# Two-layer trunk: state-space mixer, feed-forward, dilated attention, feed-forward

A Trainium2 kernel in Tile, and a series of changes to it. Each change is traced through the code, then its result is given.

The kernel streams packed weight tiles through `wpool`, splits each half into a high and a low `F32R` part, and multiplies them with activations split the same way, accumulating in four `acc` banks of PSUM. After each unit of matmuls an evacuation generator is appended to one of three `Background` queues. `step` advances the queues by one part each while the metered debts of VectorE and ScalarE are low or the step is free, and `need` advances them until a named key is in `bg.done`. A queue runs its generators in the order in which they were added, each to its end, and the order of emission decides which value of a tile a read sees. Working tiles come from the tags `slot` (28), `tmp` (6), `wide` (4) and `bg` (4); Tile adds the semaphores and the slot waits.

## The inputs

The reference program's inputs, by name, type and shape:

~~~text
x: float32 [1, 256, 2048]
mix_norm: float32 [2, 2048]
ffn_norm: float32 [2, 2048]
ssm_w_in: float32 [1, 2048, 10304]
ssm_conv_w: float32 [1, 4, 6144]
ssm_conv_b: float32 [1, 6144]
ssm_dt_bias: float32 [1, 64]
ssm_a_log: float32 [1, 64]
ssm_d: float32 [1, 64]
ssm_norm: float32 [1, 4096]
ssm_w_out: float32 [1, 4096, 2048]
attn_w_qkv: float32 [1, 2048, 9216]
attn_q_norm: float32 [1, 3, 128]
attn_k_norm: float32 [1, 3, 128]
attn_w_out: float32 [1, 1024, 2048]
ffn_w_gate: float32 [2, 2048, 5632]
ffn_w_up: float32 [2, 2048, 5632]
ffn_w_down: float32 [2, 5632, 2048]
~~~

## The kernel

This version passes the check below.

~~~python
import math
from collections import deque
from contextlib import ExitStack
import numpy as np
import concourse.bass as bass
import concourse.tile as tile
from concourse import mybir
from concourse._compat import with_exitstack
F32 = mybir.dt.float32
F32R = mybir.dt.float32r
AF = mybir.ActivationFunctionType
OP = mybir.AluOpType
AX = mybir.AxisListType
P = 128
S = 256
DM = 2048
DI = 4096
NG = 8
DFF = 5632
NEG = -1.0e30
EPS = 1e-6
class Metered:
    def __init__(self, engine, fixed, rate):
        self.engine, self.fixed, self.rate, self.used = engine, fixed, rate, 0.0
    def __getattr__(self, op):
        call = getattr(self.engine, op)
        def issue(out, *args, **kw):
            self.used += self.fixed + math.prod(out.shape[1:]) / self.rate * (6 if op == "reciprocal" else 1)
            return call(out, *args, **kw)
        return issue
class Background:
    SHARE = 1.3, 1.4
    def __init__(self, n, meters):
        self.queues = [deque() for _ in range(n)]
        self.done = set()
        self.meters = meters
        self.debt = [0.0] * len(meters)
    def add(self, q, gen):
        self.queues[q].append(gen)
    def advance(self, q):
        before = [m.used for m in self.meters]
        while q:
            try:
                next(q[0])
                break
            except StopIteration:
                q.popleft()
        self.debt = [d + m.used - b for d, m, b in zip(self.debt, self.meters, before)]
    def step(self, free=False):
        self.debt = [max(d - s, -1.4) for d, s in zip(self.debt, self.SHARE)]
        for q in self.queues:
            if free or all(d < 0.75 * s for d, s in zip(self.debt, self.SHARE)):
                self.advance(q)
    def need(self, key):
        while key not in self.done:
            assert any(self.queues), key
            for q in self.queues:
                self.advance(q)
    def drain(self):
        while any(self.queues):
            self.step()
@with_exitstack
def trunk_kernel(
    ctx: ExitStack, tc: tile.TileContext,
    x, vectors, weights, q_norm, k_norm, c_mats, c_rope, c_mask, out,
):
    nc = tc.nc
    G, T = nc.gpsimd, nc.tensor
    V, A = Metered(nc.vector, 0.1, 960.0), Metered(nc.scalar, 0.1, 1200.0)
    consts = ctx.enter_context(tc.tile_pool(name="consts", bufs=1))
    wpool = ctx.enter_context(tc.tile_pool(name="wpool", bufs=3))
    slots = ctx.enter_context(tc.tile_pool(name="slots", bufs=28))
    small = ctx.enter_context(tc.tile_pool(name="small", bufs=6))
    dram = ctx.enter_context(tc.tile_pool(name="dram", bufs=1, space=bass.MemoryType.DRAM))
    psum = ctx.enter_context(tc.tile_pool(name="psum", bufs=4, space=bass.MemoryType.PSUM))
    ctx.enter_context(tc.manual_schedule())
    uid = [0]
    def name(s):
        uid[0] += 1
        return f"{s}_{uid[0]}"
    def slot(shape, dt=F32):
        return slots.tile(shape, dt, tag="slot", bufs=28, name=name("slot"))
    def operand():
        return slot([P, 2, 2, S], F32R)
    def store(X, k, t):
        X[k], X[k + 1] = t[:, 0], t[:, 1]
    def tmp(shape, dt=F32):
        return small.tile(shape, dt, tag="tmp", bufs=6, name=name("tmp"))
    def wide():
        return small.tile([P, 384], F32, tag="wide", bufs=4, name=name("wide"))
    def acc_bank():
        return psum.tile([P, 2, 256], F32, tag="acc", bufs=4, name=name("acc"))
    def bg_bank():
        return psum.tile([P, 512], F32, tag="bg", bufs=4, name=name("bg"))
    bg = Background(3, (V, A))
    n_tiles = weights.shape[0]
    raw_tiles, ready = {}, deque()
    state = dict(issued=0, split=0, used=0)
    AHEAD = 3
    def issue():
        j = state["issued"]
        raw_tiles[j] = wpool.tile([P, 2048], F32, tag="w", bufs=3, name=name("w"))
        nc.sync.dma_start(raw_tiles[j], weights[j])
        state["issued"] += 1
    def split():
        i = state["split"]
        while state["issued"] <= min(i // 2 + 2, n_tiles - 1):
            issue()
        t = raw_tiles[i // 2][:, (i % 2) * 1024:(i % 2 + 1) * 1024]
        h = wpool.tile([P, 1024], F32R, tag="wh", bufs=4, name=name("wh"))
        l = wpool.tile([P, 1024], F32R, tag="wl", bufs=4, name=name("wl"))
        A.copy(h, t)
        V.tensor_tensor(l, t, h.bitcast(F32), OP.subtract)
        if i % 2:
            del raw_tiles[i // 2]
        ready.append((h, l))
        state["split"] += 1
    def next_half(cols):
        while state["split"] <= min(state["used"] + min(AHEAD, state["used"] // 2), 2 * n_tiles - 1):
            split()
        state["used"] += 1
        return (t.rearrange("p (k c) -> p k c", c=cols) for t in ready.popleft())
    xt = consts.tile([P, 16, S], F32, name="xres")
    cm = consts.tile([P, 256], F32, name="cm")
    tri2 = slot([P, P])
    vec = consts.tile([P, 370], F32, name="vec")
    nc.sync.dma_start(vec[:, 0:96], vectors[:, 0:96])
    for j in range(2):
        raw_tiles[j] = wpool.tile([P, 2048], F32, tag="w", bufs=3, name=name("w"))
        for h in range(2):
            k = 8 * j + 4 * h
            nc.sync.dma_start(xt[:, k:k + 4, :], x[:, k:k + 4, :])
            nc.sync.dma_start(raw_tiles[j][:, h * 1024:(h + 1) * 1024], weights[j, :, h * 1024:(h + 1) * 1024])
        state["issued"] += 1
    nc.sync.dma_start(vec[:, 96:370], vectors[:, 96:370])
    nc.sync.dma_start(cm, c_mats[:, 0:256])
    nc.sync.dma_start(tri2, c_mats[:, 256:384])
    ident, tri = cm[:, 0:128], cm[:, 128:256]
    gains, cwb, dsk, hpar = vec[:, 0:96], vec[:, 96:336], vec[:, 336:368], vec[:, 368:370]
    mhalf = consts.tile([P, 8], F32, name="mhalf")
    G.memset(mhalf, -0.5)
    ones = consts.tile([P, P], F32, name="ones")
    G.memset(ones, 1.0)
    rstd = consts.tile([P, 2], F32, name="rstd")
    rb = consts.tile([P, S], F32, name="rb")
    ssq = rb
    dtn = consts.tile([P, 2, 64], F32, name="dtn")
    bias3 = consts.tile([P, 3, 64], F32, name="bias3")
    acum = dram.tile([64, S], F32, name="acum")
    units = [0]
    busy = deque()
    def begin_unit(banks):
        while sum(n for _, n in busy) + banks > 4:
            bg.need(("evac", busy.popleft()[0]))
        u = units[0]
        busy.append((u, banks))
        units[0] += 1
        return u
    def n_unit(X, xkey, evac):
        u = begin_unit(2)
        ps = [acc_bank().rearrange("p a b -> p (a b)") for _ in range(2)]
        for k0 in range(0, 16, 2):
            h, l = next_half(512)
            bg.need((xkey, k0 // 2))
            for tb in range(2):
                for k in (k0, k0 + 1):
                    xh, xl = (X[k][:, j, tb * P:(tb + 1) * P] for j in range(2))
                    T.matmul(ps[tb], xh, h[:, k % 2, :], start=(k == 0), stop=False)
                    T.matmul(ps[tb], xh, l[:, k % 2, :], start=False, stop=False)
                    T.matmul(ps[tb], xl, h[:, k % 2, :], start=False, stop=(k == 15))
            bg.step()
        bg.add(0, evac(ps, u))
    def t_units(order, ncols, nk, X, xkey, evacs, q=0):
        nm = ncols // P
        us = [begin_unit((nm + 1) // 2) for _ in evacs]
        kk = 1024 // ncols
        pss = [[acc_bank() for _ in range((nm + 1) // 2)] for _ in evacs]
        for j, ks in order:
            for k0 in ks[::kk]:
                h, l = next_half(ncols)
                for k in range(k0, k0 + kk):
                    bg.need((xkey, k // 2))
                    xh, xl = (X[k][:, i, :] for i in range(2))
                    for m in range(nm):
                        o = pss[j][m // 2][:, m % 2, :]
                        wh, wl = (w[:, k % kk, m * P:(m + 1) * P] for w in (h, l))
                        T.matmul(o, wh, xh, start=(k == 0 and m % 2 == 0), stop=False, skip_group_check=True)
                        T.matmul(o, wh, xl, start=False, stop=False, skip_group_check=True)
                        T.matmul(o, wl, xh, start=False, stop=(k == nk - 1), skip_group_check=True)
                bg.step(units[0] == 1)
                if k0 + kk == nk:
                    bg.add(q, evacs[j](pss[j], us[j]))
    def t_unit(ncols, X, xkey, evac, q=0):
        t_units([(0, range(16))], ncols, 16, X, xkey, [evac], q)
    def p_unit(nk, X, xkey, evac):
        u = begin_unit(2)
        ps = [acc_bank() for _ in range(2)]
        for k0 in range(0, nk, 4):
            h, l = next_half(256)
            ks = range(k0, k0 + 4)
            for k in ks:
                bg.need((xkey, k // 2))
            for k, m in ([(k, m) for m in range(2) for k in ks] if k0 + 4 == nk else
                         [(k, m) for k in ks for m in range(2)]):
                xk = X[k]
                T.matmul(ps[m], h[:, k % 4, m * P:(m + 1) * P], xk, start=(k == 0), stop=False,
                         skip_group_check=True)
                T.matmul(ps[m][:, 0, :], l[:, k % 4, m * P:(m + 1) * P], xk[:, 0, :], start=False,
                         stop=(k == nk - 1), skip_group_check=True)
            bg.step()
        bg.add(0, evac(ps, u))
    XT = {}
    def squares(pair):
        sq = tmp([P, 2, S])
        A.activation(sq, xt[:, 2 * pair:2 * pair + 2, :], AF.Square)
        G.tensor_tensor(sq[:, 0, :], sq[:, 0, :], sq[:, 1, :], OP.add)
        pending.append((pair, sq))
    pending = deque()
    def add_squares():
        while pending:
            pair, sq = pending.popleft()
            if pair == 0:
                V.tensor_copy(ssq, sq[:, 0, :])
            else:
                V.tensor_tensor(ssq, ssq, sq[:, 0, :], OP.add)
    def gained(pair, gcol):
        t = operand()
        for i in range(2):
            k = 2 * pair + i
            gn = gains[:, gcol + k:gcol + k + 1]
            A.activation(t[:, i, 0, :], xt[:, k, :], AF.Copy, scale=gn)
            V.scalar_tensor_tensor(t[:, i, 1, :], xt[:, k, :], gn, t[:, i, 0, :].bitcast(F32), OP.mult, OP.subtract)
        store(XT, 2 * pair, t)
        bg.done.add(("XT", pair))
    def token_rstd(sums, rs, scale, eps):
        sp = bg_bank()
        for tb in range(2):
            T.matmul(sp[:, 2 * tb:2 * tb + 2], sums[:, tb * P:(tb + 1) * P], ones[:, 0:2],
                     start=(tb == 0), stop=True, skip_group_check=True)
        yield
        V.tensor_scalar(rs, sp[:, 0:4:2], scale, eps, OP.mult, OP.add)
        G.tensor_tensor(rs, rs, mhalf[:, 0:2], OP.pow)
    def spread(rs):
        dg = tmp([P, 2, P])
        for tb in range(2):
            G.tensor_scalar(dg[:, tb, :], ident, rs[:, tb:tb + 1], None, OP.mult)
        yield
        b = bg_bank()
        T.matmul(b[:, 0:256], ones, dg.rearrange("p a b -> p (a b)"), start=True, stop=True)
        yield
        return b[:, 0:256]
    def finish_norm():
        yield
        add_squares()
        yield
        yield from token_rstd(ssq, rstd, 1.0 / DM, EPS)
        yield
        b = yield from spread(rstd)
        A.copy(rb, b)
        bg.done.add("rstd")
        yield
    def clear_norm():
        bg.done -= {("XT", j) for j in range(8)} | {"rstd"}
        XT.clear()
    def after_residual(pairs, gcol):
        for pair in pairs:
            gained(pair, gcol)
            add_squares()
            squares(pair)
            yield
            if pair == 7:
                bg.add(1, finish_norm())
    def t_residual(nb, gcol):
        def gen(ps, u):
            for b in range(2):
                k = 4 * nb + 2 * b
                V.tensor_tensor(xt[:, k:k + 2, :], ps[b], xt[:, k:k + 2, :], OP.add)
            bg.done.add(("evac", u))
            yield
            yield from after_residual((2 * nb, 2 * nb + 1), gcol)
        return gen
    def p_residual(pair, gcol):
        def gen(ps, u):
            for m in range(2):
                k = 2 * pair + m
                for i in range(2):
                    V.tensor_tensor(xt[:, k, :], ps[m][:, i, :], xt[:, k, :], OP.add)
                if gcol is None:
                    nc.sync.dma_start(out[:, k, :], xt[:, k, :])
            bg.done.add(("evac", u))
            if gcol is None:
                return
            yield
            yield from after_residual((pair,), gcol)
        return gen
    def prep():
        for nb in range(4):
            for pair in (2 * nb, 2 * nb + 1):
                gained(pair, 0)
            add_squares()
            for pair in (2 * nb, 2 * nb + 1):
                squares(pair)
            yield
        yield from finish_norm()
        V.tensor_scalar(cwb, cwb, 0.5, None, OP.mult)
        A.activation(hpar[64:128, 1:2], hpar[64:128, 1:2], AF.Exp)
        V.tensor_scalar(hpar[64:128, 1:2], hpar[64:128, 1:2], -1.0, None, OP.mult)
        V.memset(hpar[0:64, 1:2], 1.0)
        bg.done.add("prep")
    def scaled(bank, n=2):
        u = tmp([P, n, S])
        V.tensor_tensor(u, bank[:, 0:n, :], rb[:, None, :].to_broadcast([P, n, S]), OP.mult)
        return u
    def dt_evac(ps, u):
        while "prep" not in bg.done:
            yield
        xb, e, r, q = (wide()[:, 0:S] for _ in range(4))
        V.tensor_tensor(xb, ps[0][:, 0, :], rb, OP.mult)
        bg.done.add(("evac", u))
        A.activation(xb, xb, AF.Identity, bias=hpar[:, 0:1])
        A.activation(e, xb, AF.Abs)
        A.activation(e, e, AF.Exp, scale=-1.0)
        yield
        V.tensor_scalar(r, e, 2.0, None, OP.add)
        V.reciprocal(r, r)
        yield
        V.tensor_tensor(e, e, r, OP.mult)
        V.tensor_tensor(r, e, e, OP.mult)
        yield
        V.tensor_scalar(q, r, 1.0 / 19, None, OP.mult)
        for j, c in enumerate((17, 15, 13, 11, 9, 7, 5, 3)):
            V.scalar_tensor_tensor(q, q, 1.0 / c, r, OP.add, OP.mult)
            if j % 2:
                yield
        V.scalar_tensor_tensor(q, q, 1.0, e, OP.add, OP.mult)
        V.tensor_scalar(xb, xb, 0.0, None, OP.max)
        V.scalar_tensor_tensor(q, q, 2.0, xb, OP.mult, OP.add)
        V.tensor_scalar(q, q, hpar[:, 1:2], None, OP.mult)
        yield
        b = bg_bank()
        for tb in range(2):
            T.transpose(b[:, tb * P:(tb + 1) * P], q[:, tb * P:(tb + 1) * P], ident)
        yield
        bv = b[:, 0:256].rearrange("p (t d h) -> p t d h", d=2, h=64)
        an = tmp([P, 2, 64])
        V.tensor_copy(dtn, bv[:, :, 0, :])
        V.tensor_copy(an, bv[:, :, 1, :])
        yield
        b1, b2 = bg_bank(), bg_bank()
        for c in range(2):
            T.matmul(b1[0:64, c * P:(c + 1) * P], an[:, c, :], tri, start=(c == 0), stop=True, skip_group_check=True)
        for j, (lhs, c) in enumerate(((tri, 0), (tri2, 0), (tri, 1))):
            T.matmul(b2[:, j * 64:(j + 1) * 64], lhs, an[:, c, :], start=(j == 0), stop=True, skip_group_check=True)
        yield
        at = tmp([P, S])
        V.tensor_copy(at[0:64, :], b1[0:64, 0:256])
        nc.gpsimd.dma_start(acum, at[0:64, :])
        for j, sc in enumerate((1.0, -1.0, 1.0)):
            A.mul(bias3[:, j, :], b2[:, j * 64:(j + 1) * 64], sc)
        yield
    def first_tap(u, dst, cts):
        for m, ct in enumerate(cts):
            A.activation(dst[:, m, :], u[:, m, :], AF.Identity, scale=cwb[:, 144 + ct:145 + ct],
                         bias=cwb[:, 192 + ct:193 + ct])
    def taps(u, dst, cts, js):
        for j in js:
            d = 3 - j
            for m, ct in enumerate(cts):
                V.scalar_tensor_tensor(dst[:, m, d:], u[:, m, :S - d], cwb[:, j * 48 + ct:j * 48 + ct + 1],
                                       dst[:, m, d:], OP.mult, OP.add)
    def half_tanh(v, scale):
        th = tmp([P, 2, S])
        A.activation(th, v, AF.Tanh, scale=scale)
        return th
    def gate(out_, th, v):
        V.scalar_tensor_tensor(out_, th, 1.0, v, OP.add, OP.mult)
    def bc_evac(g):
        def gen(ps, u):
            v = scaled(ps[0])
            bg.done.add(("evac", u))
            yield
            bc, cts = slot([P, 2, S]), (32 + g, 40 + g)
            first_tap(v, bc, cts)
            yield
            taps(v, bc, cts, (2, 1))
            yield
            taps(v, bc, cts, (0,))
            yield
            th = half_tanh(bc, 1.0)
            yield
            gate(bc, th, bc)
            BC[g] = bc
            yield
        return gen
    def x_evac(g):
        def gen(ps, u):
            xs = slot([P, 4, S])
            d0, d1 = xs[:, 0:2, :], xs[:, 2:4, :]
            c0, c1 = (4 * g, 4 * g + 1), (4 * g + 2, 4 * g + 3)
            v0 = scaled(ps[0])
            yield
            first_tap(v0, d0, c0)
            v1 = scaled(ps[1])
            bg.done.add(("evac", u))
            yield
            taps(v0, d0, c0, (2, 1))
            first_tap(v1, d1, c1)
            yield
            taps(v0, d0, c0, (0,))
            taps(v1, d1, c1, (2,))
            yield
            th = half_tanh(d0, 1.0)
            taps(v1, d1, c1, (1, 0))
            yield
            gate(d0, th, d0)
            th = half_tanh(d1, 1.0)
            yield
            gate(d1, th, d1)
            XS[g] = xs
            bg.add(2, ssd(g))
        return gen
    def z_evac(g):
        def gen(ps, u):
            sz = slot([P, 4, S])
            v0 = scaled(ps[0])
            yield
            t0 = half_tanh(v0, 0.5)
            v1 = scaled(ps[1])
            bg.done.add(("evac", u))
            yield
            gate(sz[:, 0:2, :], t0, v0)
            t1 = half_tanh(v1, 0.5)
            yield
            gate(sz[:, 2:4, :], t1, v1)
            SZ[g] = sz
        return gen
    BC, XS, SZ, Y = {}, {}, {}, {}
    def ssd(g):
        bc, xs = BC.pop(g), XS.pop(g)
        ac = {}
        def fetch(pair):
            ac[pair] = tmp([P, 2, S])
            h = 8 * g + 2 * pair
            nc.gpsimd.dma_start(ac[pair].rearrange("p a b -> p (a b)"),
                                acum[h:h + 2, :].rearrange("(o a) b -> o (a b)", o=1).to_broadcast([P, 512]))
        fetch(0)
        cb = bg_bank()
        T.matmul(cb[:, 0:256], bc[:, 0, 0:P], bc[:, 1, :], start=True, stop=True, skip_group_check=True)
        T.matmul(cb[:, 256:384], bc[:, 0, P:S], bc[:, 1, P:S], start=False, stop=True, skip_group_check=True)
        xps = [bg_bank(), bg_bank()]
        for tb in range(2):
            for ct in range(4):
                T.transpose(xps[tb][:, ct * P:(ct + 1) * P], xs[:, ct, tb * P:(tb + 1) * P], ident)
        yield
        fetch(1)
        cbs = wide()
        A.copy(cbs[:, P:S], cb[:, P:S])
        for c in (0, 256):
            V.tensor_tensor(cbs[:, c:c + P], cb[:, c:c + P], tri, OP.mult)
        xdt = slot([P, 2, 512])
        for tb in range(2):
            V.tensor_tensor(xdt[:, tb, :].rearrange("p (h c) -> p h c", c=64),
                            xps[tb].rearrange("p (h c) -> p h c", c=64),
                            dtn[:, tb, 8 * g:8 * g + 8, None].to_broadcast([P, 8, 64]), OP.mult)
        yield
        yb = [None, None]
        gates = [0]
        def gated(b):
            if gates[0] > b:
                return True
            if g not in SZ:
                return False
            sz = SZ[g] if b == 0 else SZ.pop(g)
            for i in range(2):
                p = 2 * b + i
                V.scalar_tensor_tensor(xs[:, p, :], xs[:, p, :], dsk[:, 4 * g + p:4 * g + p + 1],
                                       yb[b][:, i * S:(i + 1) * S], OP.mult, OP.add)
            G.tensor_tensor(xs[:, 2 * b:2 * b + 2, :], xs[:, 2 * b:2 * b + 2, :], sz[:, 2 * b:2 * b + 2, :], OP.mult)
            gates[0] += 1
            return True
        ms = {}
        for j in range(10):
            if 2 <= j:
                q = j - 2
                m = ms.pop(q)
                if q % 4 == 0:
                    yb[q // 4] = bg_bank()
                o = yb[q // 4][64 * (q % 2):64 * (q % 2) + 64, (q % 4 // 2) * S:(q % 4 // 2 + 1) * S]
                x0, x1 = (xdt[:, tb, q * 64:(q + 1) * 64] for tb in range(2))
                T.matmul(o[:, 0:256], x0, m[:, 0:256], start=(q % 4 < 2), stop=False, skip_group_check=True)
                T.matmul(o[:, 128:256], x1, m[:, 256:384], start=False, stop=True, skip_group_check=True)
            if 1 <= j < 9:
                V.tensor_tensor(ms[j - 1], ms[j - 1], cbs, OP.mult)
            if j < 8:
                h = 8 * g + j
                m = ms[j] = wide()
                row = ac[j // 2][:, j % 2, :]
                for c, r in enumerate((row[:, 0:P], row[:, P:S], row[:, P:S])):
                    A.activation(m[:, c * P:(c + 1) * P], r, AF.Relu, scale=-1.0, bias=bias3[:, c, h:h + 1])
                A.activation(m, m, AF.Exp, scale=-1.0)
                if j in (1, 3):
                    fetch(j // 2 + 2)
            if j >= 8:
                gated(0)
            yield
        while not gated(0):
            yield
        while not gated(1):
            yield
        bg.add(1, ssd_norm(g, xs))
    def ssd_norm(g, xs):
        sq = [tmp([P, 2, S]) for _ in range(2)]
        for b in range(2):
            A.activation(sq[b], xs[:, 2 * b:2 * b + 2, :], AF.Square)
        yield
        G.tensor_tensor(sq[0], sq[0], sq[1], OP.add)
        G.tensor_tensor(sq[0][:, 0, :], sq[0][:, 0, :], sq[0][:, 1, :], OP.add)
        yield
        rs = small.tile([P, 2], F32, tag="rs", bufs=1, name=name("rs"))
        yield from token_rstd(sq[0][:, 0, :], rs, 1.0 / 512, 4 * EPS)
        yield
        b = yield from spread(rs)
        for p in range(4):
            V.scalar_tensor_tensor(xs[:, p, :], xs[:, p, :], gains[:, 64 + 4 * g + p:65 + 4 * g + p], b,
                                   OP.mult, OP.mult)
        yield
        for i in range(2):
            t = operand()
            A.copy(t[:, :, 0, :], xs[:, 2 * i:2 * i + 2, :])
            V.tensor_tensor(t[:, :, 1, :], xs[:, 2 * i:2 * i + 2, :], t[:, :, 0, :].bitcast(F32), OP.subtract)
            store(Y, 4 * g + 2 * i, t)
            bg.done.add(("Y", 2 * g + i))
    bg.add(0, prep())
    bg.need(("XT", 1))
    for g in range(NG):
        t_unit(256, XT, "XT", bc_evac(g))
        if g == 0:
            t_unit(128, XT, "XT", dt_evac, 2)
        t_unit(512, XT, "XT", x_evac(g))
        t_unit(512, XT, "XT", z_evac(g))
    bg.need("rstd")
    bg.need(("evac", units[0] - 1))
    clear_norm()
    t_units(OUT0, 512, 32, Y, "Y", [t_residual(nb, 32) for nb in (0, 1)])
    for nb in (2, 3):
        t_units([(0, range(32))], 512, 32, Y, "Y", [t_residual(nb, 32)])
    Y.clear()
    H = {}
    def swiglu(j):
        def gen(ps, u):
            t = tmp([P, 2, S])
            for m in range(2):
                A.copy(t[:, m, :], ps[m][:, 1, :])
            for m in range(2):
                V.tensor_tensor(t[:, m, :], ps[m][:, 0, :], t[:, m, :], OP.add)
            bg.done.add(("evac", u))
            yield
            while "rstd" not in bg.done:
                yield
            V.tensor_tensor(t, t, rb[:, None, :].to_broadcast([P, 2, S]), OP.mult)
            A.activation(t[:, 0, :], t[:, 0, :], AF.Silu)
            V.tensor_tensor(t[:, 0, :], t[:, 0, :], t[:, 1, :], OP.mult)
            yield
            if j >= 40:
                H[j] = tmp([P, 2, S], F32R)
            elif j % 2 == 0:
                store(H, j, operand())
            o = H[j]
            A.copy(o[:, 0, :], t[:, 0, :])
            V.tensor_tensor(o[:, 1, :], t[:, 0, :], o[:, 0, :].bitcast(F32), OP.subtract)
            if j % 2:
                bg.done.add(("H", j // 2))
        return gen
    def ffn(gcol):
        for j in range(44):
            p_unit(16, XT, "XT", swiglu(j))
        bg.need(("evac", units[0] - 1))
        bg.need(("H", 21))
        clear_norm()
        for pair in range(8):
            p_unit(44, H, "H", p_residual(pair, gcol))
        H.clear()
        for b in range(22):
            bg.done.discard(("H", b))
    ffn(16)
    amask = slot([P, 2, 3, P])
    nc.gpsimd.dma_start(amask, c_mask)
    rg = slot([P, 1024])
    nc.gpsimd.dma_start(rg[:, 0:256], c_rope)
    nc.gpsimd.dma_start(rg[:, 256:640], q_norm.rearrange("o g d -> o (g d)").to_broadcast([P, 384]))
    nc.gpsimd.dma_start(rg[:, 640:1024], k_norm.rearrange("o g d -> o (g d)").to_broadcast([P, 384]))
    cos = rg[:, 0:128].rearrange("p (t d) -> p t d", d=64)
    sin = rg[:, 128:256].rearrange("p (t d) -> p t d", d=64)
    QT, KT, VN, RQ, O = {}, {}, {}, {}, {}
    def qk_evac(hf, g, kind):
        def gen(ps, u):
            gn = rg[:, 256 + (kind * 3 + g) * P:256 + (kind * 3 + g + 1) * P]
            cs = tmp([P, 2, 2, P])
            for hv in range(2):
                gh = gn[:, None, hv * 64:(hv + 1) * 64].to_broadcast([P, 2, 64])
                go = gn[:, None, (1 - hv) * 64:(2 - hv) * 64].to_broadcast([P, 2, 64])
                G.tensor_tensor(cs[:, 0, :, hv * 64:(hv + 1) * 64], cos, gh, OP.mult)
                G.tensor_tensor(cs[:, 1, :, hv * 64:(hv + 1) * 64], sin, go, OP.mult)
            G.tensor_scalar(cs[:, 1, :, 0:64], cs[:, 1, :, 0:64], -1.0, None, OP.mult)
            while "rstd" not in bg.done:
                yield
            raw = slot([P, 2, 512])
            for tb in range(2):
                V.tensor_scalar(raw[:, tb, :], ps[tb], rstd[:, tb:tb + 1], None, OP.mult)
            bg.done.add(("evac", u))
            yield
            rn = small.tile([P, 2, 4], F32, tag="rn", bufs=8, name=name("rn"))
            for tb in range(2):
                junk = tmp([P, 512])
                for h in range(4):
                    A.activation(junk[:, h * P:(h + 1) * P], raw[:, tb, h * P:(h + 1) * P], AF.Square,
                                 accum_out=rn[:, tb, h:h + 1])
            bs = []
            for tb in range(2):
                b_ = tmp([P, 4, 2, 64])
                rv = raw[:, tb, :].rearrange("p (h v d) -> p h v d", v=2, d=64)
                for hv in range(2):
                    V.tensor_tensor(b_[:, :, hv, :], rv[:, :, 1 - hv, :],
                                    cs[:, 1, tb, None, hv * 64:(hv + 1) * 64].to_broadcast([P, 4, 64]), OP.mult)
                bs.append(b_)
            yield
            s, e = (1.0, P * EPS) if kind == 0 else (1.0 / P, EPS)
            rnf = rn.rearrange("p a b -> p (a b)")
            V.tensor_scalar(rnf, rnf, s, e, OP.mult, OP.add)
            G.tensor_tensor(rnf, rnf, mhalf, OP.pow)
            for tb in range(2):
                rv = raw[:, tb, :].rearrange("p (h d) -> p h d", d=P)
                V.tensor_tensor(rv, rv, cs[:, 0, tb, None, :].to_broadcast([P, 4, P]), OP.mult)
                V.tensor_tensor(raw[:, tb, :], raw[:, tb, :], bs[tb].rearrange("p h v d -> p (h v d)"), OP.add)
            yield
            if kind == 1:
                for tb in range(2):
                    rv = raw[:, tb, :].rearrange("p (h d) -> p h d", d=P)
                    V.tensor_tensor(rv, rv, rn[:, tb, :, None].to_broadcast([P, 4, P]), OP.mult)
                yield
            else:
                RQ[hf, g] = rn
            yield
            dst = slot([P, 4, S])
            for a in range(2):
                bk = bg_bank()
                for h in (2 * a, 2 * a + 1):
                    for tb in range(2):
                        o = ((h % 2) * 2 + tb) * P
                        T.transpose(bk[:, o:o + P], raw[:, tb, h * P:(h + 1) * P], ident)
                yield
                A.copy(dst[:, 2 * a:2 * a + 2, :], bk.rearrange("p (h t) -> p h t", t=S))
            (QT if kind == 0 else KT)[hf, g] = dst
            if kind == 1 and g == 2:
                bg.add(2, attend(hf))
        return gen
    def v_evac(hf, g):
        def gen(ps, u):
            v = slot([P, 2, 512])
            A.activation(v[:, 0, :], ps[0], AF.Copy, scale=rstd[:, 0:1])
            V.tensor_scalar(v[:, 1, :], ps[1], rstd[:, 1:2], None, OP.mult)
            bg.done.add(("evac", u))
            VN[hf, g] = v
            yield
            if g == 2:
                bg.add(1, values(hf))
        return gen
    PT = {}
    def attend(hf):
        SB, ST, PB, CB = {}, {}, {}, {}
        def scores(hd):
            b0, b1, b2 = SB[hd] = bg_bank(), bg_bank(), bg_bank()
            for g in range(3):
                q, k = QT[hf, g][:, hd, :], KT[hf, g][:, hd, :]
                T.matmul(b0[:, g * P:(g + 1) * P], q[:, 0:P], k[:, 0:P], start=(g == 0), stop=True,
                         skip_group_check=True)
                o = (b1 if g < 2 else b2)[:, (g % 2) * S:(g % 2 + 1) * S]
                T.matmul(o, q[:, P:S], k, start=(g % 2 == 0), stop=True, skip_group_check=True)
        def masked(hd):
            b0, b1, b2 = SB.pop(hd)
            s0, s1 = PB[hd] = tmp([P, 3, P]), slot([P, 3, 2, P])
            for g in range(3):
                rq = RQ[hf, g]
                V.scalar_tensor_tensor(s0[:, g, :], b0[:, g * P:(g + 1) * P], rq[:, 0, hd:hd + 1],
                                       amask[:, 1, g, :], OP.mult, OP.add)
                o = (b1 if g < 2 else b2)[:, (g % 2) * S:(g % 2 + 1) * S].rearrange("p (b k) -> p b k", k=P)
                V.scalar_tensor_tensor(s1[:, g], o, rq[:, 1, hd:hd + 1], amask[:, :, g, :], OP.mult, OP.add)
        def flat(hd):
            s0, s1 = PB[hd]
            return s0.rearrange("p g k -> p (g k)"), s1.rearrange("p g b k -> p (g b k)")
        def exps(hd):
            st = ST[hd] = small.tile([P, 4], F32, tag="st", bufs=2, name=name("st"))
            for j, sf in enumerate(flat(hd)):
                V.tensor_reduce(st[:, j:j + 1], sf, AX.X, OP.max, negate=True)
                A.activation(sf, sf, AF.Exp, bias=st[:, j:j + 1], accum_out=st[:, 2 + j:3 + j])
        def normalize(hd):
            st = ST.pop(hd)
            V.reciprocal(st[:, 2:4], st[:, 2:4])
            for j, sf in enumerate(flat(hd)):
                V.tensor_scalar(sf, sf, st[:, 2 + j:3 + j], None, OP.mult)
        def transpose(hd):
            s0, s1 = PB.pop(hd)
            b0, b1, b2 = CB[hd] = bg_bank(), bg_bank(), bg_bank()
            for g in range(3):
                c = slice(g * P, (g + 1) * P)
                T.transpose(b0[:, c], s0[:, g, :], ident)
                T.transpose(b1[:, c], s1[:, g, 0, :], ident)
                T.transpose(b2[:, c], s1[:, g, 1, :], ident)
        def keep(hd):
            b0, b1, b2 = (b[:, 0:384].rearrange("p (g q) -> p g q", q=P) for b in CB.pop(hd))
            p0 = slot([P, 3, S])
            p1 = tmp([P, 3, P]) if hf == 1 and hd < 2 else wide().rearrange("p (g q) -> p g q", q=P)
            A.copy(p0[:, :, 0:P], b0)
            V.tensor_copy(p0[:, :, P:S], b1)
            A.copy(p1, b2)
            PT[hf, hd] = p0, p1
        for i in range(5):
            if i < 4:
                scores(i)
                yield
                masked(i)
                yield
            if i >= 1:
                transpose(i - 1)
            if i < 4:
                exps(i)
            yield
            if i >= 1:
                keep(i - 1)
            if i < 4:
                normalize(i)
            yield
    def values(hf):
        banks = {}
        def mix(b):
            banks[b] = bg_bank()
            for hd in (2 * b, 2 * b + 1):
                p0, p1 = PT.pop((hf, hd))
                o = banks[b][:, (hd % 2) * S:(hd % 2 + 1) * S]
                for g in range(3):
                    v = VN[hf, g]
                    T.matmul(o, v[:, 0, hd * P:(hd + 1) * P], p0[:, g, :], start=(g == 0 and hd % 2 == 0),
                             stop=False, skip_group_check=True)
                    T.matmul(o[:, P:S], v[:, 1, hd * P:(hd + 1) * P], p1[:, g, :], start=False, stop=(g == 2),
                             skip_group_check=True)
        def keep(b):
            o = banks.pop(b).rearrange("p (h t) -> p h t", t=S)
            t = operand()
            A.copy(t[:, :, 0, :], o)
            V.tensor_tensor(t[:, :, 1, :], o, t[:, :, 0, :].bitcast(F32), OP.subtract)
            store(O, 4 * hf + 2 * b, t)
            bg.done.add(("O", 2 * hf + b))
        for b in range(2):
            while (hf, 2 * b + 1) not in PT:
                yield
            mix(b)
            yield
            keep(b)
            if hf == 0:
                yield
    for hf, g, kind in QKV:
        n_unit(XT, "XT", v_evac(hf, g) if kind == 2 else qk_evac(hf, g, kind))
    bg.need(("evac", units[0] - 1))
    clear_norm()
    t_units(OUT1, 512, 8, O, "O", [t_residual(nb, 48) for nb in (0, 1)])
    for nb in (2, 3):
        t_units([(0, range(8))], 512, 8, O, "O", [t_residual(nb, 48)])
    O.clear()
    ffn(None)
    bg.drain()
OUT0 = [(0, range(0, 28)), (1, range(0, 28)), (0, range(28, 32)), (1, range(28, 32))]
OUT1 = [(0, range(0, 4)), (1, range(0, 4)), (0, range(4, 8)), (1, range(4, 8))]
_QK = [(g, kind) for g in range(3) for kind in range(2)]
QKV = ([(0, *u) for u in _QK] + [(0, 0, 2), (0, 1, 2)] + [(1, *u) for u in _QK]
       + [(0, 2, 2), (1, 0, 2), (1, 1, 2), (1, 2, 2)])
def _weights(i):
    w_in, w_out = np.asarray(i["ssm_w_in"])[0], np.asarray(i["ssm_w_out"])[0]
    w_qkv, a_out = np.asarray(i["attn_w_qkv"])[0], np.asarray(i["attn_w_out"])[0]
    gate, up, down = (np.asarray(i[n]) for n in ("ffn_w_gate", "ffn_w_up", "ffn_w_down"))
    halves = []
    def put(ks, *blocks):
        n = sum(b[2] for b in blocks)
        kk = 1024 // n
        for k0 in ks[::kk]:
            halves.append((k0, kk, blocks))
    r16 = range(16)
    for g in range(NG):
        put(r16, (w_in, 8192 + g * P, P), (w_in, 9216 + g * P, P))
        if g == 0:
            put(r16, (w_in, 10240, 64), (w_in, 10240, 64))
        put(r16, (w_in, 4096 + g * 512, 512))
        put(r16, (w_in, g * 512, 512))
    def put_out(w, order, nk):
        for j, ks in order:
            put(ks, (w, j * 512, 512))
        for nb in (2, 3):
            put(range(nk), (w, nb * 512, 512))
    def put_ffn(l):
        for j in range(44):
            put(r16, (gate[l], j * P, P), (up[l], j * P, P))
        for pair in range(8):
            put(range(44), (down[l], pair * 256, 256))
    put_out(w_out, OUT0, 32)
    put_ffn(0)
    for hf, g, kind in QKV:
        put(r16, (w_qkv, ((g * 3 + kind) * 8 + hf * 4) * P, 512))
    put_out(a_out, OUT1, 8)
    put_ffn(1)
    packed = np.empty((len(halves) // 2, P, 2048), np.float32)
    for j, (k0, kk, blocks) in enumerate(halves):
        dst = packed[j // 2, :, (j % 2) * 1024:(j % 2 + 1) * 1024].reshape(P, kk, 1024 // kk)
        c = 0
        for w, c0, n in blocks:
            dst[:, :, c:c + n] = w[k0 * P:(k0 + kk) * P, c0:c0 + n].reshape(kk, P, n).transpose(1, 0, 2)
            c += n
    assert len(halves) % 2 == 0
    return packed
_OUTS = [((128, 16, 256), "float32")]
def _constants():
    p = np.arange(128)
    tri = (p[:, None] <= p[None, :]).astype(np.float32)
    mats = np.concatenate([np.eye(128, dtype=np.float32), tri, 1 - tri], axis=1)
    inv = np.float32(10000.0) ** (-np.arange(64, dtype=np.float32) / np.float32(64))
    ang = np.arange(256, dtype=np.float32)[:, None] * inv[None, :]
    rope = np.stack([np.cos(ang), np.sin(ang)]).astype(np.float32)
    rope = rope.reshape(2, 2, 128, 64).transpose(2, 0, 1, 3).reshape(128, 256)
    mask = np.zeros((128, 2, 3, 128), np.float32)
    for b in range(2):
        dist = p[:, None] - p[None, :] + (128 if b == 0 else 0)
        for g, (window, dil) in enumerate(((128, 1), (512, 4), (2048, 16))):
            ok = (dist >= 0) & (dist <= window) & (dist % dil == 0)
            mask[:, b, g] = np.where(ok, 0.0, NEG)
    return {"mats": mats, "rope": rope, "mask": mask}
def _vectors(i):
    cols = [np.asarray(i[n]).reshape(-1, 128).T
            for n in ("mix_norm", "ffn_norm", "ssm_norm", "ssm_conv_w", "ssm_conv_b")]
    cols.append(np.repeat(np.asarray(i["ssm_d"]).reshape(32, 2).T, 64, axis=0))
    cols += [np.tile(np.asarray(i[n]).reshape(64, 1), (2, 1)) for n in ("ssm_dt_bias", "ssm_a_log")]
    return np.concatenate(cols, axis=1)
def _arrays(inputs):
    xt = np.asarray(inputs["x"])[0].T.reshape(16, 128, 256).transpose(1, 0, 2)
    given = {"x": xt, "vectors": _vectors(inputs), "weights": _weights(inputs),
             "q_norm": inputs["attn_q_norm"], "k_norm": inputs["attn_k_norm"]}
    given.update(_constants())
    return {f"in_{name}_dram": np.ascontiguousarray(a) for name, a in given.items()}
def kernel(**inputs):
    import concourse.bacc as _bacc
    import concourse.tile as _tile
    from concourse import mybir as _mybir
    from concourse.bass_utils import run_bass_kernel_spmd as _run
    nc = _bacc.Bacc("TRN2", target_bir_lowering=False, num_devices=1)
    arrays = _arrays(inputs)
    args = [nc.dram_tensor(n, a.shape, _mybir.dt.from_np(a.dtype), kind="ExternalInput").ap()
            for n, a in arrays.items()]
    for i, (shape, dtype) in enumerate(_OUTS):
        dt = _mybir.dt.from_np(np.dtype(dtype))
        args.append(nc.dram_tensor(f"out_{i}_dram", shape, dt, kind="ExternalOutput").ap())
    with _tile.TileContext(nc) as tc:
        trunk_kernel(tc, *args)
    r = _run(nc, [arrays], core_ids=[0])
    got = r.results[0]["out_0_dram"]
    return np.ascontiguousarray(got.transpose(2, 1, 0)).reshape(1, S, DM)
~~~

## The check

Each version is built for the chip and then run in the instruction-level simulator with its race detector on. The run must end, and the outputs must be finite and agree with the reference within bounds. A version can fail by a data race (a PSUM bank conflict among them), a semaphore race, a deadlock, NaN or inf, wrong values, a read of memory that it has not written, or a refusal by the build. The simulator fills memory that was never written with NaN and refuses most reads of bytes that still belong to an earlier tile. Tile gives a tile its slot at its first write; tiles of one tag take their slots in the order in which the code first writes them, while other ready work may be reordered; a deadlock over slots is found when the kernel is built.

## Change 1, to the kernel above

~~~diff
--- before.py
+++ after.py
@@ -25,11 +25,11 @@
     def __getattr__(self, op):
         call = getattr(self.engine, op)
         def issue(out, *args, **kw):
-            self.used += self.fixed + math.prod(out.shape[1:]) / self.rate * (6 if op == "reciprocal" else 1)
+            self.used += self.fixed + math.prod(out.shape[1:]) / self.rate
             return call(out, *args, **kw)
         return issue
 class Background:
-    SHARE = 1.3, 1.4
+    SHARE = 1.6, 1.6
     def __init__(self, n, meters):
         self.queues = [deque() for _ in range(n)]
         self.done = set()
@@ -323,16 +323,17 @@
         yield
         V.tensor_scalar(r, e, 2.0, None, OP.add)
         V.reciprocal(r, r)
-        yield
         V.tensor_tensor(e, e, r, OP.mult)
         V.tensor_tensor(r, e, e, OP.mult)
         yield
         V.tensor_scalar(q, r, 1.0 / 19, None, OP.mult)
-        for j, c in enumerate((17, 15, 13, 11, 9, 7, 5, 3)):
+        for c in (17, 15, 13, 11):
             V.scalar_tensor_tensor(q, q, 1.0 / c, r, OP.add, OP.mult)
-            if j % 2:
-                yield
+        yield
+        for c in (9, 7, 5, 3):
+            V.scalar_tensor_tensor(q, q, 1.0 / c, r, OP.add, OP.mult)
         V.scalar_tensor_tensor(q, q, 1.0, e, OP.add, OP.mult)
+        yield
         V.tensor_scalar(xb, xb, 0.0, None, OP.max)
         V.scalar_tensor_tensor(q, q, 2.0, xb, OP.mult, OP.add)
         V.tensor_scalar(q, q, hpar[:, 1:2], None, OP.mult)
~~~

The change charges `reciprocal` like any other op in the meters, raises `SHARE` to 1.6 for both engines, and regroups the yields of `dt_evac`. Two things are to be checked: whether `dt_evac` still emits its writes of `dtn`, `bias3` and `acum` before `ssd(0)` reads them, and whether every `tmp` and `wide` first write, in the new interleaving, waits only on readers that can still run.

`bg.add` puts `dt_evac` on queue 2 at the end of its unit, and `bg.add(2, ssd(g))` is the last statement of `x_evac(0)`, whose unit comes later. `advance` calls `next(q[0])` and pops only on `StopIteration`, so every part of `dt_evac`, however grouped, is emitted before `ssd(0)` begins. The writes of `dtn`, `acum` and `bias3` precede their reads.

`wide` has four slots. `dt_evac` fills four; `ssd`, behind it, holds `cbs` and two of `ms`. In attention the four `p1` of half 0 are read by the matmuls of `values(0)`, which write PSUM and are emitted before `attend(1)` keeps a `p1` in `wide`, since queues 0 and 1 move whenever queue 2 does.

`tmp` has six. In the mixer `z_evac` keeps at most three, `ssd` two of `ac`, `ssd_norm` two of `sq`. If all seven meet, the G add of `sq[0]` and `sq[1]`, or `gate` on `v0` and `t0`, needs no new `tmp` and frees at least one. In the feed-forward four `H` and one `t` make five; in attention `cs`, one `junk`, two `b_` and two `s0` make six. The meters alter only when parts run, and none of these counts rests on that, so every wait ends.

Verdict: it passes the check.

Result: the version passed the check.

## Change 2, on top of change 1

~~~diff
--- before.py
+++ after.py
@@ -170,7 +170,7 @@
                     T.matmul(ps[tb], xl, h[:, k % 2, :], start=False, stop=(k == 15))
             bg.step()
         bg.add(0, evac(ps, u))
-    def t_units(order, ncols, nk, X, xkey, evacs, q=0):
+    def t_units(order, ncols, nk, X, xkey, evacs):
         nm = ncols // P
         us = [begin_unit((nm + 1) // 2) for _ in evacs]
         kk = 1024 // ncols
@@ -189,9 +189,9 @@
                         T.matmul(o, wl, xh, start=False, stop=(k == nk - 1), skip_group_check=True)
                 bg.step(units[0] == 1)
                 if k0 + kk == nk:
-                    bg.add(q, evacs[j](pss[j], us[j]))
-    def t_unit(ncols, X, xkey, evac, q=0):
-        t_units([(0, range(16))], ncols, 16, X, xkey, [evac], q)
+                    bg.add(0, evacs[j](pss[j], us[j]))
+    def t_unit(ncols, X, xkey, evac):
+        t_units([(0, range(16))], ncols, 16, X, xkey, [evac])
     def p_unit(nk, X, xkey, evac):
         u = begin_unit(2)
         ps = [acc_bank() for _ in range(2)]
@@ -306,14 +306,11 @@
         A.activation(hpar[64:128, 1:2], hpar[64:128, 1:2], AF.Exp)
         V.tensor_scalar(hpar[64:128, 1:2], hpar[64:128, 1:2], -1.0, None, OP.mult)
         V.memset(hpar[0:64, 1:2], 1.0)
-        bg.done.add("prep")
     def scaled(bank, n=2):
         u = tmp([P, n, S])
         V.tensor_tensor(u, bank[:, 0:n, :], rb[:, None, :].to_broadcast([P, n, S]), OP.mult)
         return u
     def dt_evac(ps, u):
-        while "prep" not in bg.done:
-            yield
         xb, e, r, q = (wide()[:, 0:S] for _ in range(4))
         V.tensor_tensor(xb, ps[0][:, 0, :], rb, OP.mult)
         bg.done.add(("evac", u))
@@ -536,7 +533,7 @@
     for g in range(NG):
         t_unit(256, XT, "XT", bc_evac(g))
         if g == 0:
-            t_unit(128, XT, "XT", dt_evac, 2)
+            t_unit(128, XT, "XT", dt_evac)
         t_unit(512, XT, "XT", x_evac(g))
         t_unit(512, XT, "XT", z_evac(g))
     bg.need("rstd")
@@ -603,8 +600,6 @@
                 G.tensor_tensor(cs[:, 0, :, hv * 64:(hv + 1) * 64], cos, gh, OP.mult)
                 G.tensor_tensor(cs[:, 1, :, hv * 64:(hv + 1) * 64], sin, go, OP.mult)
             G.tensor_scalar(cs[:, 1, :, 0:64], cs[:, 1, :, 0:64], -1.0, None, OP.mult)
-            while "rstd" not in bg.done:
-                yield
             raw = slot([P, 2, 512])
             for tb in range(2):
                 V.tensor_scalar(raw[:, tb, :], ps[tb], rstd[:, tb:tb + 1], None, OP.mult)
~~~

The change puts `dt_evac` on queue 0 instead of queue 2 and removes its wait for `"prep"` and the wait of `qk_evac` for `"rstd"`. Two things are to be checked: whether `prep` has emitted the final writes of `rb` and `hpar` before `dt_evac` reads them, and whether `finish_norm` on queue 1 has emitted the new `rstd` before the first `qk_evac` on queue 0 reads it.

`bg.add(0, prep())` opens queue 0, `bc_evac(0)` follows after the first unit, and `dt_evac` is now third. `advance` calls `next(q[0])` and pops only on `StopIteration`. `prep` runs `finish_norm` through `yield from`, so it emits `A.copy(rb, b)` itself, and its last write is `V.memset(hpar[0:64, 1:2], 1.0)`. Both stand in program order before `dt_evac` reads `rb` and `hpar`.

The last `p_unit` of `ffn(16)` takes eleven steps, in which the generator of pair 6 finishes and both debts fall to the floor of -1.4. Pair 7's generator then enters queue 0, and the first `n_unit` takes eight steps. Step 1 charges V 1.47, leaving 0.07, under the limit of 0.75 * 1.6 = 1.2. Step 2 emits `gained`. Step 3 adds `finish_norm` to queue 1 and starts it in the same loop. Its fourth part, in step 6, emits both writes of `rstd`. `qk_evac` is added after step 8, so it reads the new value.

Verdict: it passes the check.

Result: the version passed the check.

## Change 3, to the kernel above

~~~diff
--- before.py
+++ after.py
@@ -323,7 +323,6 @@
         yield
         V.tensor_scalar(r, e, 2.0, None, OP.add)
         V.reciprocal(r, r)
-        yield
         V.tensor_tensor(e, e, r, OP.mult)
         V.tensor_tensor(r, e, e, OP.mult)
         yield
~~~

The change removes the yield between `V.reciprocal(r, r)` and the product of `e` and `r`, so `dt_evac` emits both in one advance. Two things are to be checked: whether the product still reads `r` after the reciprocal has written it, and whether the shifted metering and interleaving leave every `tmp`, `wide` and `bg` slot a release that does not depend on the tile waiting for it.

`V.reciprocal(r, r)` still stands before `V.tensor_tensor(e, e, r, OP.mult)`, and the yield emitted no instruction. The Trainium skill's page "VectorE: DVE Perf Modes" states that the drain between two Vector instructions does not make a read after a write safe; a semaphore does. Tile records the write of `r` and the read after it and orders the pair, so the product sees the reciprocal.

The merged part charges V more at once, which shifts when parts run; the bounds hold for any shift. `wide`: `dt_evac` holds four of four, and `ssd(0)`, behind it on queue 2, holds `cbs` and two of `ms`. `bg`: `ssd` holds `cb` and two `xps`, `ssd_norm` one, so four of four; `attend` holds three beside one `bk` or one bank of `mix`. `tmp`: `z_evac` three, `ssd` two, `ssd_norm` two. A seventh `tmp` is served by the G add that frees `sq[1]` or by `gate`, which frees `v0` and `t0`; neither needs a new `tmp`. Each waiter therefore likely has a release independent of it, since the G add and `gate` run on different engines.

Verdict: it passes the check.

Result: the version passed the check.

## Change 4, on top of change 2

~~~diff
--- before.py
+++ after.py
@@ -324,13 +324,11 @@
         V.tensor_tensor(r, e, e, OP.mult)
         yield
         V.tensor_scalar(q, r, 1.0 / 19, None, OP.mult)
-        for c in (17, 15, 13, 11):
+        for j, c in enumerate((17, 15, 13, 11, 9, 7, 5, 3)):
             V.scalar_tensor_tensor(q, q, 1.0 / c, r, OP.add, OP.mult)
-        yield
-        for c in (9, 7, 5, 3):
-            V.scalar_tensor_tensor(q, q, 1.0 / c, r, OP.add, OP.mult)
+            if j % 2:
+                yield
         V.scalar_tensor_tensor(q, q, 1.0, e, OP.add, OP.mult)
-        yield
         V.tensor_scalar(xb, xb, 0.0, None, OP.max)
         V.scalar_tensor_tensor(q, q, 2.0, xb, OP.mult, OP.add)
         V.tensor_scalar(q, q, hpar[:, 1:2], None, OP.mult)
~~~

The change rewrites the polynomial of `dt_evac` as one loop over eight coefficients that yields after every second, and drops the yield after the product with `e`. Two things are to be checked: whether `q` goes through the same operations in the same order, and whether `dt_evac`, with its new number of advances, has still emitted `dtn`, `bias3` and `acum` before `ssd(0)` reads them.

The tuple `(17, 15, 13, 11, 9, 7, 5, 3)` joins the two old tuples in the same order, and the loop body is the same `V.scalar_tensor_tensor(q, q, 1.0 / c, r, OP.add, OP.mult)`. The yields fall after 15, 11, 7 and 3, and then comes the product with `e`. `q`, `r` and `e` are locals of the generator and keep their tiles across a yield. The eight products with `r` and the one with `e` therefore come in the old order.

Two yields became four, so `dt_evac` has eleven emitting parts where it had nine. It sits on queue 0, added after its unit and before `x_evac(0)`. `advance` leaves `q[0]` in place until `StopIteration`, so `x_evac(0)` starts only when the last part, with the DMA into `acum` and the three `A.mul` into `bias3`, is out; `dtn` was copied two parts earlier. `bg.add(2, ssd(g))` is the last statement of `x_evac(0)`. The reads of `ssd(0)` follow all three writes, and its first `wide` follows the last reads of the four that `dt_evac` holds.

Verdict: it passes the check.

Result: the version passed the check.

## Change 5, to the kernel above

~~~diff
--- before.py
+++ after.py
@@ -312,8 +312,6 @@
         V.tensor_tensor(u, bank[:, 0:n, :], rb[:, None, :].to_broadcast([P, n, S]), OP.mult)
         return u
     def dt_evac(ps, u):
-        while "prep" not in bg.done:
-            yield
         xb, e, r, q = (wide()[:, 0:S] for _ in range(4))
         V.tensor_tensor(xb, ps[0][:, 0, :], rb, OP.mult)
         bg.done.add(("evac", u))
~~~

The change removes the loop in which `dt_evac` yields until `"prep"` is in `bg.done`, and leaves the generator on queue 2. Two things are to be checked: whether `rb`, which is also `ssq`, already holds the result of `A.copy(rb, b)` when `dt_evac` first reads it, and whether `prep` has emitted its last writes of `hpar` before `dt_evac` scales `q` by `hpar[:, 1:2]`.

`ssq = rb` makes the sum of squares and the spread norm one tile, and `A.copy(rb, b)` is emitted in the eleventh advance of `prep`. `need` makes one advance and the four free steps of the first unit four. The two steps of the `dt` unit make one: in the first the debts are 1.57 and 2.23, over the limits 0.975 and 1.05; in the second they are 0.27 and 0.83. Then `dt_evac` joins queue 2. In the next step the debts are -0.3 and -0.57, so `prep` makes advance seven, the matmuls of `token_rstd`, which charge nothing, and queue 2 starts `dt_evac`. `V.tensor_tensor(xb, ps[0][:, 0, :], rb, OP.mult)` is emitted four advances before the copy and multiplies by the sum of sixteen squares.

Queue 0 moves whenever queue 2 does, and first. `dt_evac` reads `hpar[:, 1:2]` in part eight, after at least fourteen advances of queue 0, and `prep` writes `hpar` in the twelfth. That place holds, but `dtn`, `acum` and `bias3` are built from the wrong `xb`, and all eight `ssd` groups read them.

Verdict: it gives wrong values.

Result: the version gave wrong values.

~~~text
output 0 (1, 256, 2048): relative error 1.227e+00 (under 2e-2 is asked for); farthest at (0, 25, 1785): -38.01170349121094 for 37.08745574951172
~~~
